# A change to a kernel

A Trainium2 kernel in raw Bass. Each change is traced through the code before it is run; then its result is given, and at the end why.

## The inputs

From the reference program:

~~~python
D_MODEL = 1024
BATCH = 1
SEQ = 256
DEPTH = 2
N_MIXERS = 2
N_ATTN_LAYERS = (DEPTH + 1) // 2
N_SSM_LAYERS = DEPTH // 2
HEAD_DIM = 64
N_HEADS = D_MODEL // (2 * HEAD_DIM)
Q_BLOCK = 128
REL_BUCKETS = 32
REL_MAX_DIST = 128
GROUP_CH = 16
GROUPS = D_MODEL // GROUP_CH
SSM_STATE = 64
SSM_CHUNK = 128
D_FF = 2816
FFN_RESIDUAL = 0.5
PLE_DIM = 256
N_NORMS = 8
RMS_EPS = 1e-6
NEG_INF = -1e30
DEPTH_2 = 1
N_Q_HEADS = 8
N_KV_HEADS = 2
WINDOW = 128
ATT_BLOCK = 128
N_BUCKETS = 32
MAX_DISTANCE = 128
REC_HEADS = 4
REC_KEY_DIM = 128
REC_VAL_DIM = 128
REC_CHUNK = 64
EPS = 1e-6
ATT_Q_W = N_Q_HEADS * HEAD_DIM
ATT_KV_W = N_KV_HEADS * HEAD_DIM
REC_K_W = REC_HEADS * REC_KEY_DIM
REC_V_W = REC_HEADS * REC_VAL_DIM
IN_W = ATT_Q_W + 2 * ATT_KV_W + 2 * REC_K_W + 2 * REC_V_W + 2 * D_MODEL
_drawn_inputs = setup_inputs
def setup_inputs(seed=0):
    out = dict(first_inputs(seed))
    for name, value in second_inputs(seed + 1).items():
        if name != "x":
            out[name + "_2"] = value
    return out
def setup_inputs(seed=0):
    import zlib
    import numpy as np
    out = dict(_drawn_inputs(seed))
    spreads = {}
    factors = {'ssm_lam_re': 64.0,
     'ssm_b_re': 2.856,
     'ssm_b_im': 2.865,
     'ssm_c_re': 2.846,
     'ssm_c_im': 2.875,
     'ssm_b_glu': 8.0,
     'rel_bias_2': 3.139,
     'norm_ffn1_2': 6.564,
     'norm_mix_2': 4.636,
     'attn_sinks_2': 64.0,
     'rec_norm_2': 34.198,
     'norm_ffn2_2': 6.859,
     'norm_ple_2': 64.0,
     'w_ple_gate_2': 2.921}
    for name, (base, spread) in spreads.items():
        noise = np.random.default_rng([zlib.crc32(name.encode()), seed]).standard_normal(out[name].shape)
        drawn = base * np.exp(spread * noise) if base else spread * noise
        out[name] = __import__('jax').numpy.asarray(drawn.astype(out[name].dtype))
    for name, factor in factors.items():
        out[name] = (out[name] * factor).astype(out[name].dtype)
    return out
~~~

## The kernel

This version passes the check below. Parts that the changes do not touch are left out, as marked.

~~~python
import math
from contextlib import ExitStack
import numpy as np
import concourse.bass as bass
from concourse import mybir
D = 1024
S = 256
FF = 2816
NF = FF // 128
U = 2048
HU = U // 2
NRAW = 2
NSPLIT = 4
# ... lines 14 to 30 left out
FOLDED = STARTS + GATES
# ... lines 32 to 50 left out
LAST.update(v0=ATTN_AT + 3, v2=ATTN_AT + 17, v3=ATTN_AT + 23, wo=ATTN_AT + 31, glu1=GLU_AT + 7, glu2=GLU_AT + 15, w_out=MIX_AT + 53)
# ... lines 52 to 97 left out
    def wait_ge(self, s, n):
        if self.seen.get(id(s), 0) < n:
            self.seen[id(s)] = n
            self.e.wait_ge(s, n)
class Weave:
    def __init__(self):
        self.tasks = []
    def add(self, task):
        self.tasks.append(task)
# ... lines 107 to 118 left out
        for _ in task:
# ... lines 120 to 122 left out
        self.n, self.done = 0, -1
# ... lines 124 to 127 left out
def program(nc, w, rows, cols, pT, b1c, ssm_s, ssm_b, ssm_c, ssm_cc, oh, idn, eo, x, out, scr):
    f32, f32r, i32 = mybir.dt.float32, mybir.dt.float32r, mybir.dt.int32
    ALU, ACT, AX = mybir.AluOpType, mybir.ActivationFunctionType, mybir.AxisListType
    MUL, ADD, SUB, MAX, BYP = ALU.mult, ALU.add, ALU.subtract, ALU.max, ALU.bypass
    ctx = ExitStack()
    with ctx:
        def sb(name, shape, dt=f32):
            return ctx.enter_context(nc.sbuf_tensor(name, shape, dt))
        def sem(name):
            return ctx.enter_context(nc.semaphore(name))
# ... lines 138 to 140 left out
        X = sb("X", [128, 2, D])
# ... lines 142 to 154 left out
        idt = sb("idt", [128, 128])
# ... lines 156 to 161 left out
        PS = ctx.enter_context(nc.psum_tensor("PS", [128, 8, 512], f32))
        st_at = [0]
        def stat(n=1):
            st_at[0] += n
            assert st_at[0] <= 640
            return st[:, st_at[0] - n:st_at[0]]
# ... lines 168 to 185 left out
        s_raw = [sem(f"s_raw{i}") for i in range(NRAW)]
        s_first = sem("s_first")
        s_row = [sem(f"s_row{i}") for i in range(2)]
        l_x = [sem(f"l_x{i}") for i in range(2)]
        s_nil = sem("s_nil")
        l_id, l_b1, l_ct, l_snk, l_lam, l_eo = (sem("l_" + n) for n in ("id", "b1", "ct", "snk", "lam", "eo"))
        l_pr = sem("l_pr")
        l_tab = [sem(f"l_tab{k}") for k in range(2)]
        l_big = [sem(f"l_big{k}") for k in range(2)]
        s_scr = sem("s_scr")
        l_par = sem("l_par")
        l_bc = sem("l_bc")
        l_ca = sem("l_ca")
        s_out = sem("s_out")
        s_hi, s_lo, s_used, s_y, s_half = (sem(n) for n in ("s_hi", "s_lo", "s_used", "s_y", "s_half"))
        s_gu, s_silu, s_hm, s_hT, s_hhi, s_hlo = (sem(n) for n in ("s_gu", "s_silu", "s_hm", "s_hT", "s_hhi", "s_hlo"))
        s_sq, s_yg, s_ms, s_r1, s_X, s_r2, s_xn = (sem(n) for n in ("s_sq", "s_yg", "s_ms", "s_r1", "s_X", "s_r2", "s_xn"))
        s_tr, s_xhi, s_xlo, s_mh = (sem(n) for n in ("s_tr", "s_xhi", "s_xlo", "s_mh"))
        s_bt, s_vec = sem("s_bt"), sem("s_vec")
        s_phi, s_plo, s_prj, s_gate, s_gated = (sem(n) for n in ("s_phi", "s_plo", "s_prj", "s_gate", "s_gated"))
        s_g8, s_vv, s_lam, s_lexp, s_qk = (sem(n) for n in ("s_g8", "s_vv", "s_lam", "s_lexp", "s_qk"))
# ... lines 207 to 226 stand in the diff
        ss1 = [[stat(2) for _ in range(2)] for _ in range(N_SET)]
        ss2 = [[stat(2) for _ in range(2)] for _ in range(N_SET)]
        ms1, r1, ms2, r2 = ([[stat() for _ in range(2)] for _ in range(N_SET)] for _ in range(4))
        W_OF = [1.0] * N_SET
# ... lines 231 to 242 left out
        cut = Cut(SW - 784)
# ... lines 244 to 247 left out
        cut = Cut(16 * 384)
# ... lines 249 to 265 left out
        cut = Cut()
# ... lines 267 to 280 left out
        cut = Cut(kb_at)
# ... lines 282 to 288 left out
        cut = Cut()
# ... lines 290 to 296 left out
        zc = stat()
        nil = rot[:, 0, 0:2, :].rearrange("p i n -> p (i n)")
        cut = Cut()
# ... lines 300 to 304 left out
        fq, kq, gg = h4(S), h4(S), h4(S)
        pp = [h4(S) for _ in range(2)]
        sgr = h4(S)
        ii = cut(2 * 512).rearrange("p (h n) -> p h n", h=2)
        bq = cut(4 * S)
        aT = cut(8 * 128).rearrange("p (g t) -> p g t", g=8)
        aq = h4(S)
# ... lines 312 to 332 stand in the diff
            return a.rearrange("p (g t) -> p g t", t=16)
        def half_(a, u):
            return a.rearrange("p (g u t) -> p g u t", u=2, t=16)[:, :, u, :]
        def gelu_place(m, vj):
            v, j = vj // 4, vj % 4
            src = gelu[m].rearrange("p (c j n) -> p c j n", c=4, j=4)[32 * v:32 * v + 32, :, j, :]
            return yg[32 * j:32 * j + 32, 4 * m:4 * m + 4, NCH * v:NCH * v + NCH], src
# ... lines 340 to 346 left out
        def take_turns(k, steps, hooks={}):
            at = [0, 0]
            for i, h in enumerate(ORDER_DEFER if k in DEFER else ORDER):
                steps[at[h]](k, h)
                at[h] += 1
# ... lines 352 to 365 left out
        def sync(sp):
            q = Waits(sp)
            at = [1]
# ... lines 369 to 375 left out
            def row(i):
                sp.dma_start(gr[:, i % 2, :], rows[i:i + 1, :].to_broadcast([128, D])).then_inc(s_row[i % 2], 16)
# ... lines 378 to 391 left out
            def bias_out(k):
# ... lines 393 to 397 left out
                for i, (a, o, n) in enumerate(((0, 0, 256), (256, 128, 128))):
                    src = bass.AP(tensor=scr.tensor, offset=scr.offset + k * 16 * 384 + o, ap=[[1, 128], [384, b_nh[k]], [1, n]])
                    sp.dma_start(big[k][:, :, a:a + n], src).then_inc(l_big[k], 16)
# ... lines 401 to 404 left out
            sp.dma_start(idt[:, :], idn).then_inc(l_id, 16)
# ... lines 406 to 563 left out
        def scalar(a):
            q = Waits(a)
            bg, ahead = Weave(), Ahead()
            def use(v):
                for u in ahead.upto(v):
# ... lines 569 to 574 left out
                    hi, src = whi[:, u % NSPLIT, :], raw[:, u // 2 % NRAW, u % 2 * HU:u % 2 * HU + HU]
# ... lines 576 to 765 left out
            def head_squares(h):
                at = ats[h % 2]
# ... lines 768 to 839 left out
            def tables():
                for _ in range(6):
                    yield
                for i in range(2):
# ... lines 844 to 849 left out
                    for tau in range(1, T):
# ... lines 851 to 853 left out
                        if tau == T - 1:
                            e.then_inc(s_k5, 1)
                        yield
                    q.wait_ge(s_k0, i + 1)
# ... lines 858 to 861 left out
                for i in range(0, 32, 2):
                    q.wait_ge(s_wT, i // 2 + 1)
                    a.activation(wl[:, i:i + 2, :, :], PS[:, 7, :].rearrange("p (i k n) -> p i k n", i=2, k=2), ACT.Copy).then_inc(s_wl, 1)
                    yield
            def s5():
                use(GLU_AT)
                for m in range(2):
                    q.wait_ge(s_sc, 2 * m)
                    q.wait_ge(s_rho, 1)
# ... lines 871 to 873 left out
                    a.activation(decay[:, :, 1:NCH], r.to_broadcast([128, 16, NCH - 1]), ACT.Copy).then_inc(s_dec, 1)
                for m in range(2):
                    q.wait_ge(s_ys, m + 1)
                    q.wait_ge(s_in, 8)
                    a.activation(gelu[m], flat(4 * m), ACT.Gelu_apprx_tanh).then_inc(s_gelu, 1)
                    q.wait_ge(s_gelu, m + 1)
                    for vj in range((16, 8)[m]):
                        d, p = gelu_place(m, vj)
                        a.activation(d, p, ACT.Copy).then_inc(s_ga, 1)
                    q.wait_ge(s_ga, (16, 24)[m])
                    if m:
                        q.wait_ge(s_gv, 8)
                    for c in (4 * m, 4 * m + 2):
                        f = slice(c, c + 2)
                        d = xhi[:, f, :].rearrange("p c (n v) -> p c n v", v=T)
                        a.activation(d, yg[:, f, :].rearrange("p c (v n) -> p c n v", v=T), ACT.Copy).then_inc(s_ghi, 1)
                linear("glu1", 8)
                linear("glu2", 8, tail=2, there=load_sigmoid)
            def mixers():
# ... lines 893 to 898 left out
                def recurrence():
                    for i in range(10):
                        if i == 4:
                            done.add("d")
                        if i == 9:
                            done.add("B")
                        yield
# ... lines 906 to 927 stand in the diff
                        r = slice(32 * k, 32 * k + 32)
                        e = a.activation(aT[r, :, r], A3[r], ACT.Copy)
                    e.then_inc(m_at, 1)
                    yield
                    yield
                    for b in range(2):
                        q.wait_ge(m_o, b + 1)
                        for h in range(4):
                            f = slice(128 * h, 128 * h + 128)
                            e = a.activation(xr[:, b, f], PS[:, b, f], ACT.Square, accum_out=ssr[:, 4 * b + h:4 * b + h + 1])
                        e.then_inc(m_osq, 1)
                    yield
                    yield
                    while "rg" not in done:
                        yield
                    yield
                    yield
                    yield
                    q.wait_ge(m_rec, 2)
# ... lines 947 to 952 stand in the diff
                        yield
                        yield
                        yield
                        q.wait_ge(w_nm, j + 1)
# ... lines 957 to 969 left out
                        for i in range(2):
                            e = a.activation(turned(w_TT[:, i, :]), in128(PS[:, 6 + i, 0:384]), ACT.Copy)
# ... lines 972 to 975 left out
                        a.activation(hhi[:, j, :], PS[:, 6, 0:S], ACT.Copy).then_inc(a_oh, 1)
# ... lines 977 to 980 left out
                for j in range(2):
                    q.wait_ge(s_used, pair())
                    a.activation(fq[:, 2 * j:2 * j + 2, :], two(pair_bank(n)), ACT.Sigmoid).then_inc(m_sf, 1)
                    n += 1
                for j in range(2):
                    q.wait_ge(s_used, pair())
                    a.activation(qq[:, 2 * j:2 * j + 2, :], two(4 + n % 2), ACT.Copy)
                    a.activation(gg[:, 2 * j:2 * j + 2, :], two(4 + n % 2), ACT.Copy).then_inc(m_q, 1)
                    n += 1
                bg.add(recurrence())
                for j in range(2):
                    q.wait_ge(s_used, pair())
                    a.activation(turned(flat4(aq[:, 2 * j:2 * j + 2, :])), in128(PS[:, 4 + n % 2, :]), ACT.Copy).then_inc(m_aq, 1)
# ... lines 994 to 996 left out
                a.activation(ak, PS[:, 4 + n % 2, 0:S], ACT.Copy).then_inc(m_ak, 1)
# ... lines 998 to 1000 left out
                a.activation(av, PS[:, 4 + n % 2, 0:S].rearrange("p (h n) -> p h n", h=2), ACT.Copy).then_inc(m_av, 1)
                n += 1
                v0[0] += 2
                bg.add(sliding())
                for c in range(4):
                    half_unit(v0[0], 2)
                    v0[0] += 1
# ... lines 1008 to 1015 stand in the diff
                    if j in (4, 6):
                        q.wait_ge(s_used, pair())
                        a.activation(sgr[:, j - 4:j - 2, :], two(4 + n % 2), ACT.Sigmoid).then_inc(m_rg, 1)
                        n += 1
                        bg.fill(5)
                    if j == 6:
                        done.add("rg")
                    q.wait_ge(s_used, pair())
                    if j == 0:
                        q.wait_ge(l_big[1], 32)
                        q.wait_ge(m_fs, 10)
# ... lines 1027 to 1029 left out
                while "A" not in done:
                    bg.fill()
                bg.finish(outputs)
                a.activation(xhi[:, 2:4, :], gg[:, 2:4, :], ACT.Copy).then_inc(m_rhi, 1)
                for i in range(8):
# ... lines 1035 to 1038 left out
                    for j in (2 * i - 6, 2 * i - 5) if 3 <= i < 6 else ():
                        q.wait_ge(m_mg, j + 1)
                        a.activation(m_place[j][0], sgm[j][:, 0, :], ACT.Copy).then_inc(m_phi, 1)
                q.wait_ge(s_used, v0[0])
                for j in (6, 7):
                    q.wait_ge(m_mg, j + 1)
                    a.activation(m_place[j][0], sgm[j][:, 0, :], ACT.Copy).then_inc(m_phi, 1)
# ... lines 1046 to 1075 left out
        def vector(v):
# ... lines 1077 to 1079 left out
            def use(u0):
                for u in ahead.upto(u0):
                    q.wait_ge(s_hi, u + 1)
                    hi = whi[:, u % NSPLIT, :]
                    src = raw[:, u // 2 % NRAW, u % 2 * HU:u % 2 * HU + HU]
                    lo = wlo[:, u % NSPLIT, :]
                    if u not in G_COLS:
                        v.tensor_tensor(lo, src, hi.bitcast(f32), SUB).then_inc(s_lo, 1)
# ... lines 1088 to 1143 left out
            def add_x(k, h):
# ... lines 1145 to 1150 left out
                if k in POST:
                    q.wait_ge(s_r1, n_r1(k, h))
                    q.wait_ge(s_yg, n_yg(k, h))
                    src, by = xn[:, h, :], r1[k][h]
                else:
                    src, by = y_of(k, h), W_OF[k]
# ... lines 1157 to 1295 left out
            def weighted(h):
                s, pr, at = a_s[h], prs[h % 2], ats[h % 2]
# ... lines 1298 to 1472 left out
            def s5():
# ... lines 1474 to 1520 left out
                for vj in range(8, 16):
                    d, p = gelu_place(1, vj)
                    v.tensor_copy(d, p).then_inc(s_gv, 1)
# ... lines 1524 to 1526 left out
                for h in range(2):
# ... lines 1528 to 1531 left out
                    v.tensor_tensor(z1[:, h, :], flat(2 * h), g, ADD).then_inc(s_z1, 1)
                linear("glu2", 8, tail=2)
                g = row_in(ROW_GLU[1])
                for h in range(2):
                    for i, f in enumerate((LO, HI)):
                        y_ready(q, 6, h, i == 0)
                        v.tensor_tensor(xn[:, h, f], PS[:, 4 + 2 * h + i, :], g[:, f], ADD).then_inc(s_z2, 1)
            def mixers():
# ... lines 1540 to 1544 left out
                def recurrence():
                    f5 = c5(fq)
                    fs = [0]
                    def scan_step(i):
                        fs[0] += 1
                        i.then_inc(m_fs, 1)
                    q.wait_ge(m_f, 8)
                    scan_step(v.tensor_copy(d0, flat4(fq)))
                    q.wait_ge(m_fs, 1)
# ... lines 1554 to 1556 left out
                    q.wait_ge(m_fs, 3)
                    scan_step(v.tensor_copy(d5(d1)[:, :, 0:1], f5[:, :, 0:1]))
                    yield
                    q.wait_ge(m_fs, 4)
                    scan_step(v.tensor_tensor_scan(bq, d0, d1, 0.0, MUL, ADD))
                    yield
                    q.wait_ge(m_fs, 5)
                    scan_step(v.tensor_copy(d5(d0)[:, :, 0:15], f5[:, :, 1:16]))
                    q.wait_ge(m_fs, 6)
# ... lines 1566 to 1568 left out
                    q.wait_ge(m_fs, 8)
                    scan_step(v.memset(d5(d1)[:, :, 15:16], 1.0))
                    q.wait_ge(m_fs, 9)
# ... lines 1572 to 1574 left out
                    q.wait_ge(m_fs, 10)
                    v.tensor_tensor(khf, khf, flat4(kq), MUL).then_inc(m_sc, 1)
                    yield
                    scan_step(v.tensor_copy(fin[:, 32:96, None], d5(bq)[:, :, 15:16]))
                    q.wait_ge(m_fs, 11)
                    scan_step(v.tensor_tensor(fin[:, 0:32, None], f16[:, :, 0:1], f16[:, :, 1:2], MUL))
                    q.wait_ge(m_q, 2)
                    v.tensor_tensor(bq, bq, flat4(qq), MUL).then_inc(m_sc, 1)
                    yield
                    yield
                    q.wait_ge(m_pq, 1)
                    q.wait_ge(m_sc, 2)
                    v.tensor_tensor(half_(khf, 0), half_(khf, 0), f16[:, :, 1:2].to_broadcast([128, 32, 16]), MUL).then_inc(m_kb, 1)
                    yield
                    v.tensor_tensor(half_(bq, 1), half_(bq, 1), f16[:, :, 0:1].to_broadcast([128, 32, 16]), MUL).then_inc(m_kb, 1)
                    done.add("B")
                    yield
                    for s in range(15, -1, -1):
                        i, n, k = s % 2, 16 - s, 15 - s
                        if k > 1:
                            q.wait_ge(m_p, k - 1)
                        if k:
                            q.wait_ge(m_gg, k)
                        v.tensor_tensor(c5(pp[i])[:, :, s:16], c5(gg)[:, :, s:16], c5(kq)[:, :, s:s + 1].to_broadcast([128, 64, n]), MUL).then_inc(m_pp, 1)
                        if s:
                            q.wait_ge(m_pp, k + 1)
                            v.tensor_tensor(c5(gg)[:, :, s:16], c5(gg)[:, :, s:16], c5(fq)[:, :, s:s + 1].to_broadcast([128, 64, n]), MUL).then_inc(m_gg, 1)
# ... lines 1602 to 1629 stand in the diff
                        r = slice(32 * k, 32 * k + 32)
                        e = v.tensor_copy(aT[r, :, r], A3[r])
                    e.then_inc(m_av2, 1)
                    for _ in range(4):
                        yield
                    while "rg" not in done:
                        yield
                    q.wait_ge(m_or, 1)
                    for b in range(2):
                        for h in range(4):
                            f = slice(128 * h, 128 * h + 128)
                            e = v.tensor_scalar(xr[:, b, f], PS[:, b, f], rr[:, 4 * b + h:4 * b + h + 1], None, MUL)
                        e.then_inc(m_on, 1)
# ... lines 1643 to 1645 left out
                    q.wait_ge(m_pp, 16)
                    for b in range(2):
                        q.wait_ge(m_ot, b + 1)
                        f = slice(128 * b, 128 * b + 128)
                        v.scalar_tensor_tensor(gg[:, :, f], PS[:, b, :].rearrange("p (h t) -> p h t", h=4), ct[:, 8:9],
                                               sgr[:, :, f], MUL, MUL).then_inc(m_rec, 1)
                    yield
                    yield
# ... lines 1654 to 1659 stand in the diff
                        yield
                        q.wait_ge(a_sc, 8 + j + 1)
                        q.wait_ge(l_big[1], 32)
                        if j:
                            q.wait_ge(a_exp, 8 + j)
                        v.scalar_tensor_tensor(w_s, PS[:, 6:8, 0:384], 0.125, big[1][:, j::4, :], MUL, ADD).then_inc(a_add, 1)
# ... lines 1666 to 1670 left out
                        sink = snkt[:, j::4, None].to_broadcast([128, 2, 2])
# ... lines 1672 to 1679 left out
                        v.tensor_tensor(dn, sm, es, ADD).then_inc(w_dn, 1)
# ... lines 1681 to 1683 left out
                        for c, (l, z) in enumerate(RNG):
                            v.tensor_tensor(w_pr[:, :, l:z], w_pr[:, :, l:z], dn[:, :, c:c + 1].to_broadcast([128, 2, z - l]), MUL).then_inc(w_p, 1)
# ... lines 1686 to 1699 left out
                v.tensor_tensor(lb[:, 8:12], lb[:, 8:12], lb[:, 4:8], ADD).then_inc(m_lb, 1)
# ... lines 1701 to 1705 left out
                v.tensor_scalar(lb[:, 12:16], lb[:, 0:4], -1.0, 1.0, MUL, ADD).then_inc(m_lb, 1)
                q.wait_ge(l_eo, 16)
                v.memset(s_eo[:, 63:64], 0.0).then_inc(m_zero, 1)
                for j in range(2):
                    pair()
                    for h in (2 * j, 2 * j + 1):
                        q.wait_ge(m_sf, j + 1)
                        q.wait_ge(m_lb, 7)
                        v.tensor_scalar(fq[:, h, :], fq[:, h, :], lb[:, 12 + h:13 + h], lb[:, h:h + 1], MUL, ADD).then_inc(m_f, 1)
                        q.wait_ge(m_f, 2 * h + 1)
                        v.tensor_scalar(kq[:, h, :], fq[:, h, :], -1.0, 1.0, MUL, ADD).then_inc(m_f, 1)
                pair()
                pair()
                bg.add(recurrence())
                pair()
                pair()
                half_unit(v0[0])
                half_unit(v0[0] + 1, 0)
                v0[0] += 2
                bg.add(sliding())
# ... lines 1726 to 1733 stand in the diff
                    if j in (4, 6):
                        pair()
                        bg.fill(5)
                    if j == 6:
                        done.add("rg")
                    pair()
                    bg.fill(5)
                while "A" not in done:
                    bg.fill()
                bg.finish(outputs)
                q.wait_ge(m_rhi, 2)
                v.tensor_tensor(xlo[:, 2:4, :], gg[:, 2:4, :], xhi[:, 2:4, :].bitcast(f32), SUB).then_inc(m_rlo, 1)
                for i in range(8):
# ... lines 1747 to 1750 left out
                    for j in (2 * i - 8, 2 * i - 7) if 4 <= i < 7 else ():
                        q.wait_ge(m_phi, j + 1)
                        v.tensor_tensor(m_place[j][1], sgm[j][:, 0, :], m_place[j][0].bitcast(f32), SUB).then_inc(m_plo, 1)
                    m, j0 = PROJECTED[i]
                    for j in () if m else (j0, j0 + 1):
                        q.wait_ge(s_used, v0[0])
                        q.wait_ge(m_sg, j + 1)
                        v.tensor_tensor(sgm[j], two(j), sgm[j], MUL).then_inc(m_gm, 1)
                    for j in () if m else (j0, j0 + 1):
                        q.wait_ge(m_gm, j + 1)
                        v.tensor_tensor(sgm[j][:, 0, :], sgm[j][:, 0, :], sgm[j][:, 1, :], ADD).then_inc(m_mg, 1)
                for j in (6, 7):
                    q.wait_ge(m_phi, j + 1)
                    v.tensor_tensor(m_place[j][1], sgm[j][:, 0, :], m_place[j][0].bitcast(f32), SUB).then_inc(m_plo, 1)
# ... lines 1765 to 1801 left out
        def tensor(pe):
            q = Waits(pe)
            bg = Weave()
            def mm(o, l, r, start, stop):
                return pe.matmul(o, l, r, start=start, stop=stop)
            def mm_add(o, l, r):
                return pe.matmul(o, l, r, start=False, stop=True, skip_group_check=True)
# ... lines 1809 to 1884 left out
            def fill_in(b, u, n):
                hi, _ = weight(u)
# ... lines 1887 to 1902 left out
            def transposed(k, h):
# ... lines 1904 to 1918 left out
                src = X if k in FOLDED else xn
# ... lines 1920 to 1943 left out
            def ffn(n):
# ... lines 1945 to 1978 left out
                def hidden_turned(j):
# ... lines 1980 to 1982 left out
                    for h in range(2):
                        q.wait_ge(s_hm, 2 * J + h + 1)
                        for i in range(2):
                            at = S * i + 128 * h
# ... lines 1987 to 2038 left out
            def weights_turned(h):
                at = ats[h % 2]
# ... lines 2041 to 2141 left out
            def s5():
# ... lines 2143 to 2146 left out
                q.wait_ge(s_uv, 12)
                q.wait_ge(s_cst, 16)
                for m in range(2):
                    for i in range(16 * m, 16 * m + 16):
# ... lines 2151 to 2153 left out
                        if i % 4 == 3:
                            e.then_inc(s_in, 1)
# ... lines 2156 to 2160 left out
                for m in range(2):
                    q.wait_ge(s_xr, (3, 5)[m])
# ... lines 2163 to 2174 left out
                    for ready, k, state, pairs in terms:
                        q.wait_ge(s_st, ready)
                        for i in pairs:
                            e = mm_add(yb(16 * m + i), cst[:, k, 16 * m + i, :, :].rearrange("p v n -> p (v n)"), state[:, i, :])
                    e.then_inc(s_ys, 1)
                q.wait_ge(s_gelu, 1)
                linear("glu1", x_acts, 0, ready=lambda k: q.wait_ge(s_glo, k // 2 + 1))
                q.wait_ge(s_gelu, 2)
                linear("glu2", x_acts, 4, tail=2)
            def mixers():
# ... lines 2185 to 2204 left out
                def recurrence():
                    for i in range(7):
                        if i == 4:
                            done.add("d")
                        yield
                    q.wait_ge(m_sc, 2)
                    for h in range(4):
                        for c in range(8):
                            k, g = c % 4, 2 * h + c // 4
                            e = mm_add(A3[32 * k:32 * k + 16, g, 16:32], kh[:, h, 32 * c:32 * c + 16], bq[:, S * h + 32 * c + 16:S * h + 32 * c + 32])
                    e.then_inc(m_pq, 1)
                    yield
                    yield
                    done.add("B")
                    yield
                    yield
                    for s in range(15, -1, -1):
                        i = s % 2
                        q.wait_ge(m_pp, 16 - s)
                        for k in range(4):
                            for u in range(2):
                                r = pp[i].rearrange("p h (g c u t) -> p (h g) c u t", g=2, c=4, u=2)[:, :, k, u, s:16]
                                row = 16 * u + s
# ... lines 2228 to 2281 stand in the diff
                    yield
                    while "rg" not in done:
                        yield
                    yield
                    for b in range(2):
                        q.wait_ge(m_on, b + 1)
                        for h in range(4):
                            e = pe.transpose(PS[:, b, 128 * h:128 * h + 128], xr[:, b, 128 * h:128 * h + 128], idt[:, :])
                        e.then_inc(m_ot, 1)
                    yield
# ... lines 2292 to 2297 stand in the diff
                        q.wait_ge(m_ak, 1)
                        if j:
                            q.wait_ge(a_ol, 8 + j)
                            q.wait_ge(a_aT, 8 + j)
# ... lines 2302 to 2312 left out
                        for i in range(2):
                            for c in range(3):
                                e = pe.transpose(PS[:, 6 + i, 128 * c:128 * c + 128], w_pr[:, i, 128 * c:128 * c + 128], idt[:, :])
# ... lines 2316 to 2327 left out
                        yield
                        yield
                for _ in range(4):
                    pair()
# ... lines 2332 to 2338 stand in the diff
                bank_free(nb[0])
                half_unit(u0[0], PS[:, 4 + nb[0] % 2, 0:S])
                bg.fill()
                nb[0] += 1
                bank_free(nb[0])
                hi, lo = weight(u0[0] + 1)
                for h in range(2):
                    o = PS[:, 4 + nb[0] % 2, 128 * h:128 * h + 128]
                    for k in range(8):
                        f = slice(128 * k, 128 * k + 128)
# ... lines 2349 to 2355 left out
                bg.add(sliding())
                for c in range(4):
                    hi, lo = weight(u0[0])
                    u0[0] += 1
                    for k in range(2):
                        kt = 2 * c + k
                        f = slice(512 * k, 512 * k + 512)
                        for h in range(2):
                            l_hi, l_lo = (z[:, kt, 128 * h:128 * h + 128] for z in (xhi, xlo))
                            mm(PS[:, h, :], l_hi, hi[:, f], kt == 0, False)
                            mm(PS[:, h, :], l_hi, lo[:, f], False, False)
# ... lines 2367 to 2374 stand in the diff
                    if j in (4, 6):
                        pair()
                        bg.fill(5)
                    if j == 6:
                        done.add("rg")
                    pair()
                    bg.fill(5)
                while "A" not in done:
                    bg.fill()
                bg.finish(outputs)
# ... lines 2385 to 2398 left out
                for n, ks in enumerate(((0, 1), (2, 3))):
                    q.wait_ge(m_rlo, n + 1)
# ... lines 2401 to 2408 left out
                q.wait_ge(m_gm, 4)
                q.wait_ge(m_rec, 2)
                linear("w_out", m_place, 0, tail=2, ready=lambda k: q.wait_ge(m_plo, k + 1))
# ... lines 2412 to 2486 left out
    cut = lambda m, j: m[:, 128 * j:128 * j + 128]
# ... lines 2488 to 2562 left out
def kernel(**inputs):
# ... lines 2564 to 2569 left out
    scr = nc.dram_tensor("scratch", (2, 16, 384), mybir.dt.float32).ap()
# ... lines 2571 to 2574 left out
~~~

## The check

Each version is built for the chip and then run in the instruction-level simulator with its race detector on. The run must end, and the outputs must be finite and agree with the reference within bounds. A version can fail by a data race, a semaphore race, a deadlock, NaN or inf, wrong values, a read of memory that it has not written, or a refusal by the build. The simulator fills memory that was never written with NaN and refuses most reads of bytes that still belong to an earlier tile.

## Change 1, to the kernel above

~~~diff
--- before.py
+++ after.py
@@ -207,20 +207,21 @@
         a_sc, a_add, a_max, a_exp, a_rc, a_at, a_pt, a_aT, a_av, a_sq, a_r, a_on, a_xt, a_oh, a_ol = (
             sem("a_" + n) for n in
             ("sc", "add", "max", "exp", "rc", "at", "pt", "aT", "av", "sq", "r", "on", "xt", "oh", "ol"))
-        s_turn, s_rho, s_e1, s_rot, s_dec, s_sc, s_c0, s_k0, s_k5, s_wT, s_xr, m_gg, m_Sv, m_av2, m_sf = (
-            sem(n) for n in ("s_turn", "s_rho", "s_e1", "s_rot", "s_dec", "s_sc", "s_c0", "s_k0", "s_k5", "s_wT", "s_xr", "m_gg", "m_Sv", "m_av2", "m_sf"))
+        s_turn, s_rho, s_e1, s_rot, s_dec, s_sc, s_c0, s_k0, s_k5, s_wT, s_xr, m_gg, m_av2, m_sf = (
+            sem(n) for n in ("s_turn", "s_rho", "s_e1", "s_rot", "s_dec", "s_sc", "s_c0", "s_k0", "s_k5", "s_wT", "s_xr", "m_gg", "m_av2", "m_sf"))
         s_vc, s_gc, s_sin, s_zc, s_zk, s_sp, s_kp, s_kb, s_wt, s_wl, s_cst = (
             sem(n) for n in ("s_vc", "s_gc", "s_sin", "s_zc", "s_zk", "s_sp", "s_kp", "s_kb", "s_wt", "s_wl", "s_cst"))
-        s_ga, s_gv, s_u, s_uv, s_z0, s_in, s_st, s_ys, s_gelu, s_ghi, s_glo, s_z1, s_z2, s_sig = (
-            sem(n) for n in ("s_ga", "s_gv", "s_u", "s_uv", "s_z0", "s_in", "s_st", "s_ys", "s_gelu", "s_ghi", "s_glo",
-                             "s_z1", "s_z2", "s_sig"))
+        s_ga, s_gv, s_u, s_uv, s_in, s_st, s_ys, s_gelu, s_ghi, s_glo, s_z1, s_z2 = (
+            sem(n) for n in ("s_ga", "s_gv", "s_u", "s_uv", "s_in", "s_st", "s_ys", "s_gelu", "s_ghi", "s_glo",
+                             "s_z1", "s_z2"))
         m_lb, m_lexp, m_aT, m_zero, m_f, m_q, m_aq, m_ak, m_av, m_ii, m_rg, m_sg = (
             sem(n) for n in ("m_lb", "m_lexp", "m_aT", "m_zero", "m_f", "m_q", "m_aq", "m_ak", "m_av", "m_ii", "m_rg", "m_sg"))
-        m_fs, m_sc, m_pq, m_kb, m_p, m_pp, m_kt, m_kT, m_s, m_S, m_so = (
-            sem(n) for n in ("m_fs", "m_sc", "m_pq", "m_kb", "m_p", "m_pp", "m_kt", "m_kT", "m_s", "m_S", "m_so"))
+        m_fs, m_sc, m_pq, m_kb, m_p, m_pp, m_kt, m_kT, m_s, m_S = (
+            sem(n) for n in ("m_fs", "m_sc", "m_pq", "m_kb", "m_p", "m_pp", "m_kt", "m_kT", "m_s", "m_S"))
+        m_x, m_ex, m_kd = (sem(n) for n in ("m_x", "m_ex", "m_kd"))
         w_mx, w_nm, w_dn, w_p = (sem(n) for n in ("w_mx", "w_nm", "w_dn", "w_p"))
-        m_at, m_o, m_osq, m_or, m_on, m_ot, m_rec, m_rhi, m_rlo, m_pj, m_gm, m_mg, m_phi, m_plo = (
-            sem(n) for n in ("m_at", "m_o", "m_osq", "m_or", "m_on", "m_ot", "m_rec", "m_rhi", "m_rlo", "m_pj", "m_gm", "m_mg",
+        m_at, m_o, m_osq, m_or, m_on, m_ot, m_rec, m_rhi, m_rlo, m_gm, m_mg, m_phi, m_plo = (
+            sem(n) for n in ("m_at", "m_o", "m_osq", "m_or", "m_on", "m_ot", "m_rec", "m_rhi", "m_rlo", "m_gm", "m_mg",
                              "m_phi", "m_plo"))
         mh = stat(16)
         warm = stat()
@@ -312,21 +313,23 @@
         ak = cut(S)
         av = cut(2 * 128).rearrange("p (h n) -> p h n", h=2)
         w_s, w_pr, w_TT = (cut(768).rearrange("p (i n) -> p i n", i=2) for _ in range(3))
-        stt = cut(2 * 512).rearrange("p (c n) -> p c n", c=2)
-        khT = cut(2 * 512).rearrange("p (h n) -> p h n", h=2)
+        stt, khT = cut(512), cut(512)
         sgm = [a.rearrange("p (m t) -> p m t", m=2) for a in [wk[:, 512 * j:512 * j + 512] for j in range(2)] + [cut(512) for _ in range(6)]]
         qq, kh = (xn[:, m, :].rearrange("p (h t) -> p h t", h=4) for m in range(2))
         khf = flat4(kh)
         d0, d1 = wk[:, :], flat4(pp[1])
         lb = stat(16)
-        fin = stat(96)
+        fin, t64 = stat(96), stat(16)
         f16 = fin[:, 32:96].rearrange("p (g u) -> p g u", u=2)
         w_st = [[stat(4).rearrange("p (i c) -> p i c", c=2) for _ in range(5)] for _ in range(4)]
         ssr, msr, rr = stat(8), stat(8), stat(8)
         xr = xn[:, 0, :].rearrange("p (b n) -> p b n", b=2)
         zero = s_eo[:, 63:64]
         A3 = PS[:, 3, 0:S].rearrange("p (g t) -> p g t", t=32)
-        b5 = bq.rearrange("p (h c t) -> p h c t", h=4, c=8)
+        A6 = PS[:, 3, S:2 * S].rearrange("p (g t) -> p g t", t=32)
+        bh = bq.rearrange("p (h t) -> p h t", h=4)
+        def blocks(a, t):
+            return a.rearrange("p (q e t) -> p q e t", e=2, t=t)
         def c5(a):
             return a.rearrange("p h (c t) -> p (h c) t", t=16)
         def d5(a):
@@ -906,22 +909,32 @@
                     for s in range(17):
                         yield
                     done.add("A")
+                    bg.add(outputs)
+                def states():
+                    while "B" not in done:
+                        yield
+                    yield
+                    q.wait_ge(m_x, 1)
+                    q.wait_ge(m_aT, 1)
+                    for k in (0, 2):
+                        r = slice(32 * k, 32 * k + 32)
+                        a.activation(aT[r, :, 32 * k + 32:32 * k + 64], A6[r], ACT.Copy).then_inc(m_ex, 1)
+                    yield
+                    yield
+                    q.wait_ge(m_x, 2)
+                    for b in range(2):
+                        src = PS[64 * b:64 * b + 64, 2, 0:256].rearrange("p (h t) -> p h t", h=4)
+                        a.activation(aT[0:64, b::2, 64:128], src, ACT.Copy).then_inc(m_ex, 1)
+                    yield
+                    yield
+                    q.wait_ge(m_kt, 1)
+                    a.activation(khT, PS[:, 2, :], ACT.Copy).then_inc(m_kT, 1)
+                    yield
+                    yield
+                    q.wait_ge(m_s, 1)
+                    a.activation(stt, PS[:, 2, :], ACT.Copy).then_inc(m_S, 1)
+                    yield
                 def later():
-                    while "B" not in done:
-                        yield
-                    for h in range(2):
-                        yield
-                        q.wait_ge(m_kt, h + 1)
-                        a.activation(khT[:, h, :], PS[:, 2, :], ACT.Copy).then_inc(m_kT, 1)
-                        yield
-                    for c in range(7):
-                        yield
-                        if c == 0:
-                            q.wait_ge(m_s, 1)
-                            a.activation(stt[:, 0, :], PS[:, 2, :], ACT.Copy).then_inc(m_S, 1)
-                        yield
-                    while "A" not in done:
-                        yield
                     q.wait_ge(m_p, 16)
                     q.wait_ge(m_aT, 1)
                     for k in range(2):
@@ -947,6 +960,7 @@
                     a.activation(phi[:, 0:2, :], gg[:, 0:2, :], ACT.Copy).then_inc(m_rhi, 1)
                     yield
                     yield
+                outputs = later()
                 def sliding():
                     for j in range(4):
                         mx, nm, es, sm, dn = w_st[j]
@@ -1008,8 +1022,7 @@
                 q.wait_ge(s_used, v0[0])
                 for h in range(2):
                     a.activation(ii[:, h, :], PS[:, h, :], ACT.Copy).then_inc(m_ii, 1)
-                outputs = later()
-                bg.add(outputs)
+                bg.add(states())
                 for j in range(8):
                     while j < 2 and "d" not in done:
                         bg.fill()
@@ -1602,28 +1615,33 @@
                         yield
                     yield
                     done.add("A")
+                    bg.add(outputs)
+                def states():
+                    while "B" not in done:
+                        yield
+                    yield
+                    q.wait_ge(m_x, 1)
+                    q.wait_ge(m_fs, 12)
+                    q.wait_ge(m_kb, 2)
+                    f32s = fin[:, 0:32].rearrange("p (q e) -> p q e", e=2)
+                    kk, bb = blocks(khf, 32), blocks(bq, 32)
+                    v.tensor_tensor(t64[:, 0:16, None], f32s[:, :, 0:1], f32s[:, :, 1:2], MUL).then_inc(m_fs, 1)
+                    v.tensor_tensor(kk[:, :, 0, :], kk[:, :, 0, :], f32s[:, :, 1:2].to_broadcast([128, 16, 32]), MUL).then_inc(m_kd, 1)
+                    v.tensor_tensor(bb[:, :, 1, :], bb[:, :, 1, :], f32s[:, :, 0:1].to_broadcast([128, 16, 32]), MUL).then_inc(m_kd, 1)
+                    yield
+                    yield
+                    q.wait_ge(m_x, 2)
+                    q.wait_ge(m_fs, 13)
+                    q.wait_ge(m_kd, 2)
+                    f64s = t64.rearrange("p (g e) -> p g e", e=2)
+                    kk, bb = blocks(khf, 64), blocks(bq, 64)
+                    v.tensor_tensor(kk[:, :, 0, :], kk[:, :, 0, :], f64s[:, :, 1:2].to_broadcast([128, 8, 64]), MUL).then_inc(m_kd, 1)
+                    v.tensor_tensor(bb[:, :, 1, :], bb[:, :, 1, :], f64s[:, :, 0:1].to_broadcast([128, 8, 64]), MUL).then_inc(m_kd, 1)
+                    yield
+                    yield
+                    yield
+                    yield
                 def later():
-                    while "B" not in done:
-                        yield
-                    for _ in range(4):
-                        yield
-                    for c in range(7):
-                        yield
-                        if c:
-                            q.wait_ge(m_s, c + 1)
-                            q.wait_ge(m_fs, 12)
-                            if c == 1:
-                                q.wait_ge(m_S, 1)
-                            else:
-                                q.wait_ge(m_Sv, 4 * (c - 1))
-                                q.wait_ge(m_so, c - 1)
-                            for h in range(4):
-                                f = slice(128 * h, 128 * h + 128)
-                                v.scalar_tensor_tensor(stt[:, c % 2, f], stt[:, (c - 1) % 2, f], fin[:, 8 * h + c:8 * h + c + 1],
-                                                       PS[:, 2, f], MUL, ADD).then_inc(m_Sv, 1)
-                        yield
-                    while "A" not in done:
-                        yield
                     q.wait_ge(m_p, 16)
                     q.wait_ge(m_aT, 1)
                     for k in (2, 3):
@@ -1654,6 +1672,7 @@
                     q.wait_ge(m_rhi, 1)
                     v.tensor_tensor(plo[:, 0:2, :], gg[:, 0:2, :], phi[:, 0:2, :].bitcast(f32), SUB).then_inc(m_rlo, 1)
                     yield
+                outputs = later()
                 def sliding():
                     for j in range(4):
                         mx, nm, es, sm, dn = w_st[j]
@@ -1726,8 +1745,7 @@
                 for c in range(4):
                     half_unit(v0[0], 2)
                     v0[0] += 1
-                outputs = later()
-                bg.add(outputs)
+                bg.add(states())
                 for j in range(8):
                     while j < 2 and "d" not in done:
                         bg.fill()
@@ -2228,54 +2246,64 @@
                                 e = mm_add(A3[32 * k:32 * k + 32, :, row:16 * u + 16], s_eo[:, 31 - row:63 - row], r)
                         e.then_inc(m_p, 1)
                         yield
+                    yield
                     done.add("A")
+                    bg.add(outputs)
+                def states():
+                    while "B" not in done:
+                        yield
+                    q.wait_ge(m_kb, 2)
+                    for h in range(4):
+                        for c in (0, 2, 4, 6):
+                            k = c % 4
+                            e = mm_add(A6[32 * k:32 * k + 32, 2 * h + c // 4, :], kh[:, h, 32 * c:32 * c + 32],
+                                       bh[:, h, 32 * c + 32:32 * c + 64])
+                    e.then_inc(m_x, 1)
+                    yield
+                    yield
+                    q.wait_ge(m_kd, 2)
+                    for h in range(4):
+                        for b in range(2):
+                            at = 128 * b
+                            e = mm(PS[64 * b:64 * b + 64, 2, 64 * h:64 * h + 64], kh[:, h, at:at + 64], bh[:, h, at + 64:at + 128], True, True)
+                    e.then_inc(m_x, 1)
+                    yield
+                    yield
+                    q.wait_ge(m_kd, 3)
+                    q.wait_ge(m_ex, 4)
+                    for h in range(4):
+                        e = pe.transpose(PS[:, 2, 128 * h:128 * h + 128], kh[:, h, 0:128], idt[:, :])
+                    e.then_inc(m_kt, 1)
+                    yield
+                    yield
+                    q.wait_ge(m_ii, 2)
+                    q.wait_ge(m_kT, 1)
+                    for h in range(4):
+                        f = slice(128 * h, 128 * h + 128)
+                        e = mm(PS[:, 2, f], khT[:, f], ii[:, 0, f], True, True)
+                    e.then_inc(m_s, 1)
+                    yield
+                    yield
+                    q.wait_ge(m_S, 1)
+                    q.wait_ge(m_kd, 4)
+                    for h in range(4):
+                        o, st_ = PS[:, 1, 128 * h:128 * h + 128], stt[:, 128 * h:128 * h + 128]
+                        if h:
+                            mm_add(o, bh[:, h, 128:256], st_)
+                        else:
+                            mm(o, bh[:, h, 128:256], st_, True, True)
+                    yield
                 def later():
-                    while "B" not in done:
-                        yield
-                    for h in range(2):
-                        if h:
-                            q.wait_ge(m_kT, 1)
-                        q.wait_ge(m_kb, 1)
-                        for i in range(4):
-                            e = pe.transpose(PS[:, 2, 128 * i:128 * i + 128], kh[:, i, 128 * h:128 * h + 128], idt[:, :])
-                        e.then_inc(m_kt, 1)
-                        yield
-                        yield
-                    q.wait_ge(m_ii, 2)
-                    q.wait_ge(m_kT, 2)
-                    mm(PS[0:32, 0, 0:64], zero.to_broadcast([128, 32]), khT[:, 0, 0:64], True, True)
-                    for c in range(7):
-                        r = slice(32 * (c % 4), 32 * (c % 4) + 32)
-                        if c == 1:
-                            q.wait_ge(m_S, 1)
-                        elif c:
-                            q.wait_ge(m_Sv, 4 * (c - 1))
-                        for h in range(4):
-                            f = slice(128 * h, 128 * h + 128)
-                            e = mm(PS[:, 2, f], khT[r, c // 4, f], ii[r, c // 4, f], True, True)
-                        e.then_inc(m_s, 1)
-                        yield
-                        yield
-                        q.wait_ge(m_kb, 2)
-                        if c:
-                            q.wait_ge(m_Sv, 4 * c)
-                        else:
-                            q.wait_ge(m_S, 1)
-                        n, k = c + 1, (c + 1) % 4
-                        for h in range(4):
-                            f = slice(128 * h, 128 * h + 128)
-                            o = PS[32 * k:32 * k + 32, n // 4, f]
-                            e = mm_add(o, b5[:, h, n, :], stt[:, c % 2, f]) if h else mm(o, b5[:, h, n, :], stt[:, c % 2, f], True, True)
-                        e.then_inc(m_so, 1)
-                    while "A" not in done:
-                        yield
-                    yield
                     q.wait_ge(m_at, 1)
                     q.wait_ge(m_av2, 1)
+                    q.wait_ge(m_ex, 4)
                     for b in range(2):
                         for h in range(4):
                             f = slice(128 * h, 128 * h + 128)
-                            e = mm_add(PS[:, b, f], aT[:, 2 * h + b, :], ii[:, b, f])
+                            if b:
+                                e = mm_add(PS[:, b, f], aT[:, 2 * h + b, :], ii[:, b, f])
+                            else:
+                                e = mm(PS[:, b, f], aT[:, 2 * h + b, :], ii[:, b, f], True, True)
                         e.then_inc(m_o, 1)
                     yield
                     yield
@@ -2292,6 +2320,7 @@
                     yield
                     yield
                     yield
+                outputs = later()
                 def sliding():
                     for j in range(4):
                         q.wait_ge(m_aq, 2)
@@ -2332,7 +2361,7 @@
                 q.wait_ge(l_eo, 16)
                 q.wait_ge(m_f, 8)
                 q.wait_ge(m_zero, 1)
-                mm(PS[:, 3, 0:S], zero.to_broadcast([128, 128]), fq[:, 0, :], True, True)
+                mm(PS[:, 3, :], zero.to_broadcast([128, 128]), fq[:, 0:2, :], True, True)
                 bg.add(recurrence())
                 pair()
                 pair()
@@ -2367,8 +2396,7 @@
                             e = mm(PS[:, h, :], l_lo, hi[:, f], False, kt == 7)
                     e.then_inc(s_used, 1)
                     bg.fill(2)
-                outputs = later()
-                bg.add(outputs)
+                bg.add(states())
                 for j in range(8):
                     while j < 2 and "d" not in done:
                         bg.fill()
~~~

### Trace

1. Hunks in order.
- Semaphores: `m_Sv`, `s_z0`, `s_sig`, `m_so`, `m_pj` go; `m_x`, `m_ex`, `m_kd` come.
- Buffers: `stt` and `khT` shrink from 1024 to 512 floats each; `t64 = stat(16)`; `A6 = PS[:, 3, S:2*S]`, the second half of bank 3; `bh`; `blocks`; `b5` goes.
- Scalar: new `states()` copies A6 and bank 2 into `aT`, then copies `khT` and `stt`. `outputs` is added at "A".
- Vector: new `states()` scales `khf` and `bq` at block sizes 32 and 64. The seven-step state chain goes.
- Tensor: new `states()` writes A6, bank 2 and bank 1. `later()` starts bank 0 with `mm(..., True, True)`. The zeroing matmul covers all of bank 3. One yield moves ahead of "A".
- Each engine adds `states()` where `later()` was added.

2. Do the removed semaphores leave waits behind? `m_Sv` and `m_so` were waited on only in the removed Vector and Tensor chains. No printed line uses `s_z0`, `s_sig` or `m_pj`. Their uses in omitted lines cannot be judged.

3. Is A6 initialised? `mm(PS[:, 3, :], zero.to_broadcast([128, 128]), fq[:, 0:2, :], True, True)` streams 2*256 = 512 columns, one bank of fp32. All of `fq` is written, by `m_f` >= 8. The matmul writes zeros and sets the bits on four quadrants. The later `mm_add` into A3 and A6 has start=False and accumulates on zero. No later printed matmul in this recurrence starts a group in bank 3.

4. Do the 32-blocks have the right indices? Take h=0.
- c=0: k=0, rows 0:32, g=0, keys 0:32, queries 32:64.
- c=2: rows 64:96, queries 96:128.
- c=6: k=2, g=1, keys 192:224, queries 224:256.
- Scalar copies rows 32k to `aT[r, :, 32k+32:32k+64]`, giving columns 32:64 and 96:128. This fits the diagonal placement `aT[r, :, r]`.

5. Is the decay scaling ordered? Tensor reads `kh` and `bh` after `m_kb` = 2. Vector waits for `m_x` = 1, `m_fs` = 12 and `m_kb` = 2, then scales even key blocks by the odd block's factor and odd query blocks by the even block's. `m_kd` becomes 2, and Tensor waits for that.
- For b=1 the second level uses keys 128:192 and queries 192:256, into rows 64:128 of bank 2.
- Vector waits for `m_x` = 2, `m_fs` = 13 (written by the `t64` multiply) and `m_kd` = 2 before the third and fourth scalings. Every overwrite follows its readers.
- remove

6. Does bank 2 get overwritten too soon? Scalar copies it twice, bringing `m_ex` to 4. The transposes wait for 4. The state matmul waits for `m_kT` = 1, and Scalar reads it at `m_s` = 1. The b=1 copy takes source partitions 64:128 to destination 0:64. That is right, because `aT` partitions are source positions inside each half.

7. Is the state right? `khT[:, f]` holds 128 positions by 128 key channels, so `mm(..., khT[:, f], ii[:, 0, f])` gives the state after half 0. `bh[:, h, 128:256]` waits for `m_kd` = 4 and `m_S` = 1. In bank 1, h=0 starts and clears the bank's bits. h=1..3 find clear bits at their own columns and overwrite. Later `mm_add` adds `aT` times `ii[:, 1]`. In bank 0 each h is a complete one-matmul group. Both banks were evacuated by `m_ii` = 2. The arithmetic closes.

8. Can the tasks deadlock? Numbering the segments of `states()` on Tensor: `m_x` 1 at 1, `m_x` 2 at 3, `m_kt` at 5, `m_s` at 7, last matmuls at 9. Vector scales at 2 and 4. Scalar copies at 2, 4, 6 and 8. Each dependency points to an earlier segment. Tensor reaches "A" one round later than before, but its `later()` has lost its leading yield. No cycle appears in the printed lines.

9. Who else uses bank 3 while Scalar reads A6? Scalar's wait is `q.wait_ge(m_x, 1)`, then `a.activation(aT[r, :, 32 * k + 32:32 * k + 64], A6[r], ACT.Copy)` for k=0 and k=2, reading quadrants 0 and 2 of bank 3. Tensor's other task is `mm_add(A3[32 * k:32 * k + 32, :, row:16 * u + 16], ...)`, which writes all four quadrants of bank 3 for s from 15 to 0. A3 is columns 0:256 and A6 is 256:512, so bytes are disjoint but bank and quadrants are shared.

10. Does something keep Tensor back until those copies end?
- Tensor becomes eligible to start `states()` at its "B", before its first s step. It increments `m_x` and yields.
- The recurrence goes on: s=15 waits `m_pp` >= 1, s=8 waits `m_pp` >= 8, s=0 waits `m_pp` >= 16. Vector increments `m_pp` and waits only on `m_p`, `m_gg` and `m_pp` in that loop.
- Vector's `states()` waits on `m_x`, not `m_ex`. Tensor's first wait on `m_ex` is `q.wait_ge(m_ex, 4)` before the transposes, two stages later.
- `pair()` and `sliding()` may wait for Scalar, but `bg.fill(5)` issues recurrence steps between pairs, and no wait tied to the A6 copy guards the next one.

11. Could the s loop be over by then? Tensor has two yields after "B", then sixteen s steps. `states()` is added after four `bg.fill(2)`, and `m_x` 1 needs only `m_kb` 2. About ten recurrence segments precede "B", so the sixteen steps overlap `states()`. The omitted Weave lines decide the exact position, but "A" is still awaited after the j loop.

12. Is a shared bank with disjoint columns harmless? The Trainium skill's page on PSUM says a Tensor write and a Scalar read of one bank and quadrant at once raise `PSUM_COLLISION`, even at disjoint columns, and asks for guarding by bank × quadrant. The earlier version read bank 3 only after `m_p` = 16, with Scalar on quadrants 0 and 1 and Vector on 2 and 3. The new A6 read happens before `m_p` = 16.

13. Remaining places. The `stat` total against 640 cannot be formed from the printed lines; `t64` adds 16. The cut space shrinks by 1024 floats. `aT` writes are disjoint, and `q.wait_ge(m_aT, 1)` precedes them.

14. Weighing: decay values, indices, bits, bank 2 reuse and wait order close. The fault found is the A6 read in bank 3, quadrants 0 and 2, unordered with the Tensor writes of the s loop. It depends on conflicts being judged by bank rather than by bytes. The forecast is a PSUM bank conflict reported as a data race. If only bytes are compared, nothing else found would stop the kernel.

Verdict before the run: it fails with a data race (chance of passing: 42 in 100).

### Result

The version failed with a data race.

~~~text
PsumBankConflict: PSUM bank conflict (core 0): PE WRITE(PS) and the earlier Activation READ(PS) both use PSUM bank 3, partitions 0-31, and nothing orders them: the earlier instruction is Activation instruction #1151 and engine PE is only synchronized with Activation instructions through #1149.
Prior Instruction I-3293 : ACT Activation wait:S[m_aT]>=1 out=[dt.float32@SC_set+11296:[[21248, 32], [128, 8], [1, 32]]] in=[dt.float32@PS_set+1792:[[4096, 32], [1, 256]], 0, 1, 0] func=ActivationFunctionType.Copy  update:S[m_ex]++1
Current Instruction I-14036 :  PE Matmult wait:S[m_pp]>=1 out=[dt.float32@PS_set+1551:[[4096, 32], [32, 8]]] in=[dt.float32@SC_set+7183:[[21248, 128], [128, 8]], dt.float32@eo_t_set+16:[[64, 128], [1, 32]]] start_tensor_calc=False stop_tensor_calc=True tile_size=(128, 32) tile_position=(0, 0) 
~~~

## Trying a fix

Steps 9 to 12 found this fault. The prior instruction I-3293, Activation #1151, is the `A6` copy in bank 3; the current I-14036, which waits for `m_pp` at 1, is the first step of the s loop. A repair must separate or order them. Moving `A6` to bank 2, guarded by `m_ex`, leaves the s loop unblocked.

~~~diff
--- before.py
+++ after.py
@@ -327,5 +327,5 @@
         zero = s_eo[:, 63:64]
         A3 = PS[:, 3, 0:S].rearrange("p (g t) -> p g t", t=32)
-        A6 = PS[:, 3, S:2 * S].rearrange("p (g t) -> p g t", t=32)
+        A6 = PS[:, 2, S:2 * S].rearrange("p (g t) -> p g t", t=32)
         bh = bq.rearrange("p (h t) -> p h t", h=4)
         def blocks(a, t):
@@ -2257,10 +2257,11 @@
                         for c in (0, 2, 4, 6):
                             k = c % 4
-                            e = mm_add(A6[32 * k:32 * k + 32, 2 * h + c // 4, :], kh[:, h, 32 * c:32 * c + 32],
-                                       bh[:, h, 32 * c + 32:32 * c + 64])
+                            e = mm(A6[32 * k:32 * k + 32, 2 * h + c // 4, :], kh[:, h, 32 * c:32 * c + 32],
+                                   bh[:, h, 32 * c + 32:32 * c + 64], True, True)
                     e.then_inc(m_x, 1)
                     yield
                     yield
                     q.wait_ge(m_kd, 2)
+                    q.wait_ge(m_ex, 2)
                     for h in range(4):
                         for b in range(2):
~~~

Bank 3 then has no reader before `m_p` reaches 16. Each `A6` block is one complete matmul, so it needs no zeroed bank. The new `m_ex` wait ends both copies before Tensor rewrites bank 2, and they sit in an earlier segment, so a cycle is unlikely. The risk is a left-out use of bank 2 near "B", or a second fault hidden so far; the earlier version also wrote bank 2 from that point. Chance of passing: 80 in 100.

The patched version passed the check.

The run confirms the patch under this check, `m_ex` wait included; the patched version was not run on a chip. It cures the fault: the A6 copies and the s loop now use different banks. It gives up the overlap of those copies with Tensor's second-level matmuls. `mm(PS[:, 3, :], ...)` still zeroes columns 256:512 of bank 3, which A6 no longer needs. The forecast's view of a cycle rested partly on the left-out Weave lines.

## Why change 1 failed

The deciding rule, given by the message and by the Trainium skill's PSUM page, is that engines are kept apart by bank and quadrant, not by address. Before the change, the recurrence's copies out of bank 3 waited for `m_p` = 16, after the whole s loop.

A chip would be harmed whenever the two overlap: the skill page gives `PSUM_COLLISION` and mostly wrong data for colliding readers.

The trace in hindsight. The forecast of a data race was right. Steps 9, 10 and 12 decided it and hold.

Steps 10 and 11 rested partly on the left-out Weave, `pair()` and `sliding()` lines. The message settles that nothing there ordered the first s step behind the k=0 copy. It also settles step 14's doubt: disjoint bytes do not excuse a shared bank and quadrant. The k=2 copy, quadrant 2, was likely exposed in the same way, though the message does not name it; the patched version moves both copies to bank 2.

To carry over. When a new intermediate is put in the free columns of a PSUM bank that Tensor is still writing, check that every Scalar or Vector access to it, read or write, is ordered with all accesses by other engines to the same bank and quadrant, including those of another interleaved task.
